# A change to a kernel

A Trainium2 kernel in Tile for eight cores. Each change is traced through the code before it is run; then its result is given, and at the end why.

## The inputs

From the reference program:

~~~python
D_MODEL = 1024
BATCH = 1
SEQ = 1024
DEPTH = 1
GRID_W = 64
CTX_LEN = 256
N_MIXERS = 2
N_MOD = 6
NORM_EPS = 1e-6
NA_HEADS = 16
NA_HEAD_DIM = D_MODEL // NA_HEADS
NA_WIN_H = 8
NA_WIN_W = 16
HY_FILTER_WIDTH = 64
HY_EMB_DIM = 33
HY_BANDS = (HY_EMB_DIM - 1) // 2
HY_SHORT_WIDTH = 3
HY_DECAY_TARGET = 1e-2
HY_SHORT_DECAY_PCT = 0.3
HY_LONG_DECAY_PCT = 1.5
D_FF = 2816
FFN_CONV_WIDTH = 3
kernel_name = 'hybrid_na_hyena_diffusion_block'
~~~

The reference program's inputs, by name, type and shape, before any split over the cores:

~~~text
x: bfloat16 [1, 1024, 1024]
c: bfloat16 [1, 1024]
ctx: bfloat16 [1, 256, 1024]
c_ctx: bfloat16 [1024]
l0_w_mod: bfloat16 [1024, 6144]
l0_b_mod: bfloat16 [6144]
l0_norm1: bfloat16 [1024]
l0_norm2: bfloat16 [1024]
l0_na_w_qkv: bfloat16 [1024, 3072]
l0_na_q_gain: bfloat16 [64]
l0_na_k_gain: bfloat16 [64]
l0_na_rpb: bfloat16 [16, 15, 31]
l0_na_w_o: bfloat16 [1024, 1024]
l0_ffn_w_up: bfloat16 [1024, 5632]
l0_ffn_conv_w: bfloat16 [3, 2816]
l0_ffn_conv_b: bfloat16 [2816]
l0_ffn_w_down: bfloat16 [2816, 1024]
l1_w_mod: bfloat16 [1024, 6144]
l1_b_mod: bfloat16 [6144]
l1_norm1: bfloat16 [1024]
l1_norm2: bfloat16 [1024]
l1_hy_w_in: bfloat16 [1024, 3072]
l1_hy_b_in: bfloat16 [3072]
l1_hy_short_w: bfloat16 [3, 3072]
l1_hy_short_b: bfloat16 [3072]
l1_hy_f_w1: bfloat16 [33, 64]
l1_hy_f_b1: bfloat16 [64]
l1_hy_f_w2: bfloat16 [64, 64]
l1_hy_f_b2: bfloat16 [64]
l1_hy_f_w3: bfloat16 [64, 64]
l1_hy_f_b3: bfloat16 [64]
l1_hy_f_wout: bfloat16 [64, 2048]
l1_hy_f_freq: bfloat16 [64]
l1_hy_d_bias: bfloat16 [1024]
l1_hy_w_out: bfloat16 [1024, 1024]
l1_hy_b_out: bfloat16 [1024]
l1_ffn_w_up: bfloat16 [1024, 5632]
l1_ffn_conv_w: bfloat16 [3, 2816]
l1_ffn_conv_b: bfloat16 [2816]
l1_ffn_w_down: bfloat16 [2816, 1024]
~~~

## The kernel

This version passes the check below. Lines that stand in the diff are not repeated here, as marked.

~~~python
# ... lines 1 to 6 stand in the diff
H16 = mybir.dt.float16
ALU = mybir.AluOpType
AF = mybir.ActivationFunctionType
AX = mybir.AxisListType
ET = mybir.EngineType
G8 = [list(range(8))]
CORES = ("core_a", "core_b", "hbm")
D = 1024
KC0 = [0, 8, 24, 40]
NKC = [23, 31, 31, 24]
KR0 = [0, 4]
NKR = [11, 12]
MSK = {0: 0, 1: 1, 2: 1, 3: 2}
NEG = 1.0e30
EPS = 1e-6
def input_shard_spec():
    return {
        "l0_na_rpb": (CORES, None, None),
        "l0_ffn_conv_w": (None, CORES),
        "l0_ffn_conv_b": (CORES,),
    }
def _masks():
    m = np.zeros((128, 6, 12 * 31), np.float32)
    for g in range(2):
        for q3, j in ((0, 0), (1, 1), (2, 3)):
            nk, nc_ = NKR[g], NKC[j]
            for p in range(128):
                qr = 8 * g + 7 - p // 16
                qc = 16 * j + 15 - p % 16
                r0 = min(max(qr - 4, 0), 8)
                c0 = min(max(qc - 8, 0), 48)
                kr = KR0[g] + np.arange(nk)
                kc = KC0[j] + np.arange(nc_)
                ok = ((kr >= r0) & (kr < r0 + 8))[:, None] & ((kc >= c0) & (kc < c0 + 16))[None, :]
                m[p, g * 3 + q3, : nk * nc_] = np.where(ok, 0.0, NEG).reshape(-1)
    return m.astype(ml_dtypes.bfloat16)
def kernel(tc, ins, outs):
    nc = tc.nc
    import contextlib
    with contextlib.ExitStack() as es:
        cp = es.enter_context(tc.tile_pool(name="const", bufs=1))
        wp = es.enter_context(tc.tile_pool(name="work", bufs=2))
# ... lines 49 to 54 stand in the diff
        def tp_tile():
            return pp.tile([128, 1024], H16, tag="tp", name="tp")
        def s_tile():
            return pp.tile([128, 1024], F32, tag="S", name="S")
        DEP = mybir.DependencyInfo(mybir.DependencyClass.Sync, mybir.DependencyReason.DATA)
        def after(inst, other):
            tc.add_manual_dep(inst.ins, other.ins.name, DEP, reason="prefetch order")
        crow = T([16, 128], BF, "crow")
        identb_d = nc.inline_tensor(np.eye(128).astype(ml_dtypes.bfloat16), name="ident_b")
        identb = T([128, 128], BF, "identb")
        nc.scalar.dma_start(out=crow[0:8, :], in_=ins["c"][0].rearrange("(a b) -> a b", b=128))
        nc.scalar.dma_start(out=crow[8:16, :], in_=ins["c_ctx"][:].rearrange("(a b) -> a b", b=128))
        nc.scalar.dma_start(out=identb[:], in_=identb_d[:])
        wm1 = T([128, 8, 256], BF, "wm1", "wm1")
        nc.sync.dma_start(
            out=wm1[:], in_=ins["l0_w_mod"].rearrange("(k p) f -> p k f", p=128)[:, :, bass.ds(pid * 256, 256)]
        )
        bm1 = T([1, 256], BF, "bm1")
        nc.sync.dma_start(out=bm1[:], in_=ins["l0_b_mod"][bass.ds(pid * 256, 256)].unsqueeze(0))
        vec = T([16, 128], BF, "vec")
        nc.sync.dma_start(out=vec[0:8, :], in_=ins["l0_norm1"][:].rearrange("(a b) -> a b", b=128))
        nc.sync.dma_start(out=vec[8:16, :], in_=ins["l0_norm2"][:].rearrange("(a b) -> a b", b=128))
        xin = T([128, 10, D], BF, "xin", "xin")
        xsrc = ins["x"][0].rearrange("(t p) d -> p t d", p=128)
        for t in range(0, 4, 2):
            nc.sync.dma_start(out=xin[:, t:t + 2, :], in_=xsrc[:, t:t + 2, :])
        wqkv = T([128, 8, 384], BF, "wqkv", "wqkv")
        wq_src = ins["l0_na_w_qkv"].rearrange("(k p) f -> p k f", p=128)
        def load_w(i):
            nc.sync.dma_start(out=wqkv[:, :, i * 128:(i + 1) * 128], in_=wq_src[:, :, bass.ds(pid * 128 + i * 1024, 128)])
        load_w(2)
        for t in range(4, 8, 2):
            nc.sync.dma_start(out=xin[:, t:t + 2, :], in_=xsrc[:, t:t + 2, :])
        idf_d = nc.inline_tensor(np.concatenate([np.eye(128), np.eye(128)[::-1]], axis=1).astype(np.float16), name="ident_h")
        idf = T([128, 256], H16, "idf")
        nc.sync.dma_start(out=idf[:], in_=idf_d[:])
        ident, flip = idf[:, 0:128], idf[:, 128:256]
        load_w(0)
        load_w(1)
        gk = T([2, 128], BF, "gk")
        for i, nm in enumerate(("l0_na_q_gain", "l0_na_k_gain")):
            nc.sync.dma_start(out=gk[i:i + 1, :].rearrange("o (h d) -> o h d", h=2),
                              in_=ins[nm][:].unsqueeze(0).unsqueeze(0).broadcast_to([1, 2, 64]))
        nc.sync.dma_start(out=xin[:, 8:10, :], in_=ins["ctx"][0].rearrange("(t p) d -> p t d", p=128))
        mk_d = nc.inline_tensor(_masks(), name="na_masks")
        mk = T([128, 6, 372], BF, "mk")
        nc.sync.dma_start(out=mk[:], in_=mk_d[:])
        cvr = T([4, 352], BF, "cvr")
        nc.sync.dma_start(out=cvr[0:3, :], in_=ins["l0_ffn_conv_w"][:, :])
        nc.sync.dma_start(out=cvr[3:4, :], in_=ins["l0_ffn_conv_b"][:].unsqueeze(0))
        identf_d = nc.inline_tensor(np.eye(64).astype(np.float32), name="ident_f")
        identf = T([64, 64], F32, "identf")
# ... lines 107 to 112 stand in the diff
        NPAD = 155
        tab = nc.dram_tensor("rpb_tab", [1, 1240], BF)
        nc.gpsimd.dma_start(out=zt[0:1, NPAD:NPAD + 930], in_=ins["l0_na_rpb"].rearrange("h a b -> (h a b)").unsqueeze(0))
        nc.gpsimd.dma_start(out=tab[:, :], in_=zt[:])
        TL = 520
        Tall = T([128, 2, TL], BF, "Tall")
        for h in range(2):
            nc.gpsimd.dma_start(
                out=Tall[:, h, :],
                in_=bass.AP(tensor=tab, offset=NPAD + h * 465 - 132, ap=[[31, 8], [1, 16], [1, TL]]),
            )
        ones = T([128, 1], BF, "ones")
        nc.vector.memset(ones[:], 1.0)
        mhalf = T([128, 1], F32, "mhalf")
        nc.vector.memset(mhalf[:], -0.5)
        epsc = T([128, 1], F32, "epsc")
        nc.vector.memset(epsc[:], EPS)
        onesr = T([1, 2], BF, "onesr")
        nc.vector.memset(onesr[:], 1.0)
        vsb = T([128, 8, 2, 65], H16, "vsb")
        nc.vector.memset(vsb[:], 1.0)
        vctx = T([128, 2, 2, 65], H16, "vctx")
        nc.vector.memset(vctx[:], 1.0)
        Bt = {}
        for g in range(2):
            for q3, j in ((0, 0), (1, 1), (2, 3)):
                for h in range(2):
                    Bt[g, q3, h] = T([128, 256 + NKR[g] * NKC[j]], BF, f"B{g}{q3}{h}")
                    nc.vector.memset(Bt[g, q3, h][:, 0:256], 0.0)
        def rsqrt(out, in_, n):
            nc.scalar.activation(out, in_, AF.Ln, bias=epsc[:, 0:1], scale=1.0 / n)
            nc.scalar.activation(out, out, AF.Exp, scale=-0.5)
        wm2 = T([128, 8, 512], BF, "wm2", "wm2")
        bm2 = T([1, 512], BF, "bm2")
        xo = T([128, D], BF, "xo")
        for i in range(2):
            nc.sync.dma_start(out=wm2[:, 4 * i:4 * i + 4, :], in_=ins["l0_w_mod"].rearrange("(k p) f -> p k f", p=128)[:, 4 * i:4 * i + 4, bass.ds(pid * 512 + 2048, 512)])
        nc.sync.dma_start(out=bm2[:], in_=ins["l0_b_mod"][bass.ds(pid * 512 + 2048, 512)].unsqueeze(0))
        for hf in range(2):
            nc.sync.dma_start(out=xo[hf * 64:(hf + 1) * 64, :], in_=ins["x"][0, bass.ds(pid * 64 + hf * 512, 64), :])
        vps = pp.tile([128, 64], BF, tag="tp", name="vps")
        nc.tensor.transpose(vps[:, 0:16], crow[:], identb[0:16, 0:16])
        craw = T([128, 16], F32, "craw")
        nc.vector.tensor_copy(craw[:], vps[:, 0:16])
        ce = T([128, 16], F32, "ce")
        nc.scalar.activation(ce[:], craw[:], AF.Exp, scale=-1.0)
        nc.vector.tensor_scalar(ce[:], ce[:], 1.0, None, ALU.add)
        nc.vector.reciprocal(ce[:], ce[:])
        sc = T([128, 8, 2], H16, "sc")
        nc.vector.tensor_tensor(sc[:].rearrange("p k c -> p c k"), craw[:].rearrange("p (c k) -> p c k", c=2),
                                ce[:].rearrange("p (c k) -> p c k", c=2), ALU.mult)
        mps = mm_tile()
        for ch in range(2):
            o = mps[:, ch * 2:ch * 2 + 2]
            for k in range(8):
                nc.tensor.matmul(o, wm1[:, k, ch * 128:(ch + 1) * 128], sc[:, k, :], start=(k == 0), stop=False)
            nc.tensor.matmul(o, bm1[0:1, ch * 128:(ch + 1) * 128], onesr[:], start=False, stop=True)
        m1 = T([128, 4], F32, "m1")
        nc.vector.tensor_copy(m1[:], mps[:, 0:4])
        m1all = T([128, 8, 4], F32, "m1all")
        with tc.collective(replica_groups=G8, shared_outs=[m1all[:]], sems=1) as cc:
            (rs,) = cc.sems
            n = cc.remote_dma_broadcast_einops(m1all[:], m1[:], remote_sem=rs, repeat="R p f -> S p R f")
            cc.wait_inc(rs, n, acquire=[m1all[:]])
# ... lines 177 to 192 stand in the diff
        nc.vector.tensor_copy(vecT[:], vps2[:, 0:16])
        N1, N2 = vecT[:, 0:8], vecT[:, 8:16]
        A1 = T([128, 8, 2], F32, "A1")
        SH1 = T([128, 8, 2], H16, "SH1")
        nc.vector.tensor_scalar(A1[:].rearrange("p k c -> p (k c)"), m1all[:, 4:8, :].rearrange("p r f -> p (r f)"), 1.0, None, ALU.add)
        nc.vector.tensor_tensor(A1[:], A1[:], N1.unsqueeze(2).broadcast_to([128, 8, 2]), ALU.mult)
        nc.vector.tensor_copy(SH1[:].rearrange("p k c -> p (k c)"), m1all[:, 0:4, :].rearrange("p r f -> p (r f)"))
        wx = T([128, 8, 384], H16, "wx")
        wc = T([128, 8, 256], H16, "wc")
        for k in range(8):
            nc.vector.tensor_scalar(wx[:, k, 256:384], wqkv[:, k, 256:384], A1[:, k, 0:1], None, ALU.mult)
        brow = [T([128, 384], F32, "brow0"), T([128, 256], F32, "brow1")]
        bcol = T([128, 6], H16, "bcol")
        def bias_cols(chunks):
            ps = mm_tile()
            for i in chunks:
                for k in range(8):
                    nc.tensor.matmul(ps[:, 2 * i:2 * i + 2], wqkv[:, k, i * 128:(i + 1) * 128], SH1[:, k, :], start=(k == 0), stop=(k == 7))
            lo, hi = 2 * chunks[0], 2 * chunks[-1] + 2
            nc.vector.tensor_copy(bcol[:, lo:hi], ps[:, lo:hi])
        def bias_row(c, chunks):
            ps = mm_tile()
            for i in chunks:
                nc.tensor.matmul(ps[:, i * 128:(i + 1) * 128], bcol[:, 2 * i + c:2 * i + c + 1].broadcast_to([128, 128]), ident, start=True, stop=True)
            lo, hi = 128 * chunks[0], 128 * chunks[-1] + 128
            d = 128 * c
# ... lines 219 to 234 stand in the diff
        vs4 = vsb[:].rearrange("p (i e) h d -> p i e (h d)", e=2)
        for j in range(4):
            for u in range(2):
                for e in range(2):
# ... lines 239 to 244 stand in the diff
            n = 128 if i < 2 else 96
            nc.tensor.transpose(gp[0:n, 2 + 4 * i:6 + 4 * i], cvr[:, i * 128:i * 128 + n], identb[0:4, 0:4])
        gT32 = T([128, 14], F32, "gT32")
        nc.vector.memset(gT32[:], 0.0)
        nc.vector.tensor_copy(gT32[:, 0:10], gp[:, 0:10])
        nc.vector.tensor_copy(gT32[0:96, 10:14], gp[0:96, 10:14])
        qkg = T([128, 1], F32, "qkg")
        nc.vector.tensor_tensor(qkg[:], gT32[:, 0:1], gT32[:, 1:2], ALU.mult)
# ... lines 253 to 264 stand in the diff
            off = 132 + (KR0[g] - 8 * g) * 31 + (KC0[j] - 16 * j)
# ... lines 266 to 309 stand in the diff
        wup = T([128, 8, 2, 352], BF, "wup")
        wu_src = ins["l0_ffn_w_up"].rearrange("(k p) f -> p k f", p=128)
        for i in range(2):
            for kk in range(0, 8, 4):
                after(nc.sync.dma_start(out=wup[:, kk:kk + 4, i, :], in_=wu_src[:, kk:kk + 4, bass.ds(pid * 352 + i * 2816, 352)]), last_qk[2])
        wdA = T([128, 3, 3, D], BF, "wdA", "big1")
        wdB = T([128, 3, 3, D], BF, "wdB")
        wdC = T([128, 3, D], BF, "wdC", "wqkv")
        wdD = T([128, 3, D], BF, "wdD")
        wdn = [wdB[:, 0], wdB[:, 1], wdB[:, 2], wdD[:], wdA[:, 0], wdA[:, 1], wdA[:, 2], wdC[:]]
        def load_wdn(s, dep):
            after(nc.sync.dma_start(out=wdn[s][:, 0:2, :], in_=ins["l0_ffn_w_down"][s * 352:s * 352 + 256, :].rearrange("(t p) f -> p t f", p=128)), dep)
            after(nc.sync.dma_start(out=wdn[s][0:96, 2, :], in_=ins["l0_ffn_w_down"][s * 352 + 256:s * 352 + 352, :]), dep)
        for s in range(3):
            load_wdn(s, last_qk[8])
        mps = mm_tile()
        for ch in range(4):
            o = mps[:, ch * 2:ch * 2 + 2]
            for k in range(8):
                nc.tensor.matmul(o, wm2[:, k, ch * 128:(ch + 1) * 128], sc[:, k, :], start=(k == 0), stop=False)
            nc.tensor.matmul(o, bm2[0:1, ch * 128:(ch + 1) * 128], onesr[:], start=False, stop=True)
        m2 = T([128, 4], F32, "m2")
        nc.vector.tensor_copy(m2[:], mps[:, 0:8].rearrange("p (a b) -> p a b", b=2)[:, :, 0])
        m2all = T([128, 32], F32, "m2all")
        with tc.collective(replica_groups=G8, shared_outs=[m2all[:]], sems=1) as cc:
            (rs,) = cc.sems
            n = cc.remote_dma_broadcast_einops(m2all[:].rearrange("p (r f) -> p r f", r=8), m2[:], remote_sem=rs, repeat="R p f -> S p R f")
            cc.wait_inc(rs, n, acquire=[m2all[:]])
        A2 = T([128, 8], F32, "A2")
        nc.vector.tensor_scalar(A2[:], m2all[:, 16:24], 1.0, None, ALU.add)
        nc.vector.tensor_tensor(A2[:], A2[:], N2, ALU.mult)
        G1, SH2, G2 = m2all[:, 0:8], m2all[:, 8:16], m2all[:, 24:32]
        xoT = T([128, 8, 128], BF, "xoT")
        tpb = pp.tile([128, 1024], BF, tag="tp", name="tpb")
        for k in range(8):
            nc.tensor.transpose(tpb[:, k * 128:(k + 1) * 128], xo[:, k * 128:(k + 1) * 128], identb[:])
        nc.vector.tensor_copy(xoT[:], tpb[:].rearrange("p (k r) -> p k r", k=8))
# ... lines 347 to 409 stand in the diff
                n = cc.remote_dma_broadcast_einops(oTr[g][:], oTs[g][:], remote_sem=rs, rearrange="R P S F -> S P R F")
                cc.wait_inc(rs, n, acquire=[oTr[g][:]])
        x1T = [T([128, 8, 64], F32, f"x1T{g}") for g in range(2)]
# ... lines 413 to 439 stand in the diff
                n = cc.remote_dma_broadcast_einops(h2all[g], h2[g][:].rearrange("p k r -> p (k r)"), remote_sem=rs, repeat="R p f -> S p R f")
                cc.wait_inc(rs, n, acquire=[h2all[g]])
        gT = [T([128, 3, 512], BF, f"gT{g}", ("mk", "gT1")[g]) for g in range(2)]
        gTr = [T([128, 8, 3, 64], BF, f"gTr{g}", f"wm{g + 1}") for g in range(2)]
        edge = T([128, 3, 4], F32, "edge")
# ... lines 445 to 480 stand in the diff
            e2 = wp.tile([128, 3], F32, tag="e2", name="e2")
            nc.scalar.activation(e2[:], e[:], AF.Gelu)
            nc.vector.tensor_tensor(gT[0][:, :, 511], e2[:], edge[:, :, 1], ALU.mult)
        def exchange_g(g):
            with tc.collective(replica_groups=G8, shared_outs=[gTr[g][:]], sems=1) as cc:
                (rs,) = cc.sems
                n = cc.remote_dma_broadcast_einops(gTr[g][:], gT[g][:].rearrange("p t (s f) -> p t s f", s=8), remote_sem=rs,
                                                   rearrange="R P t S F -> S P R t F")
# ... lines 489 to 532 stand in the diff
~~~

## The check

Each version is built for the chip and then run in the instruction-level simulator with its race detector on. The run must end, and the outputs must be finite and agree with the reference within bounds. A version can fail by a data race, a semaphore race, a deadlock, NaN or inf, wrong values, a read of memory that it has not written, or a refusal by the build. The simulator fills memory that was never written with NaN and refuses most reads of bytes that still belong to an earlier tile. Tile gives a tile its slot at its first write; tiles of one tag take their slots in the order in which the code first writes them, while other ready work may be reordered; a deadlock over slots is found when the kernel is built.

## Change 1, to the kernel above

~~~diff
--- before.py
+++ after.py
@@ -1,6 +1,6 @@
 import numpy as np
 import ml_dtypes
-from concourse import mybir
+from concourse import act_sets, mybir
 import concourse.bass as bass
 F32 = mybir.dt.float32
 BF = mybir.dt.bfloat16
@@ -49,6 +49,7 @@
         pp = es.enter_context(tc.tile_pool(name="psum", bufs=2, space=bass.MemoryType.PSUM))
         def T(shape, dt, name, tag=None):
             return cp.tile(shape, dt, name=name, tag=tag or name)
+        es.enter_context(tc.manual_schedule(engines={ET.PE, ET.Activation, ET.DVE, ET.SP, ET.Pool}))
         pid = nc.sync.partition_id()
         def mm_tile():
             return pp.tile([128, 512], F32, tag="mm", name="mm")
@@ -107,6 +108,7 @@
         nc.sync.dma_start(out=identf[:], in_=identf_d[:])
         warm = T([128, 1], F32, "warm")
         nc.vector.memset(warm[:], 1.0)
+        nc.scalar.add_instruction(mybir.InstLoadActFuncSet(name=nc.get_next_instruction_name(), act_func_set_id=[a.name for a in act_sets.SETS].index("natural_log_exp_and_others"), engine=ET.Activation, ins=[], outs=[]))
         nc.scalar.activation(warm[:], warm[:], AF.Ln)
         zt = T([1, 1240], BF, "zt")
         nc.vector.memset(zt[:], 0.0)
@@ -177,16 +179,20 @@
         xT = T([128, 8, 1280], BF, "xT", "big1")
         ss = T([128, 10], F32, "ss")
         rstd = T([128, 10], F32, "rstd")
-        for t in range(10):
+        def x_tile(t):
             tp = pp.tile([128, 1024], BF, tag="tp", name="tpx")
             for k in range(8):
                 nc.tensor.transpose(tp[:, k * 128:(k + 1) * 128], xin[:, t, k * 128:(k + 1) * 128], identb[:])
             nc.vector.tensor_copy(xT[:, :, t * 128:(t + 1) * 128], tp[:].rearrange("p (k r) -> p k r", k=8))
+        def x_stat(t):
             junk = wp.tile([128, D], BF, tag="w2", name="junk", bufs=4)
             nc.scalar.activation(junk[:], xin[:, t, :], AF.Square, accum_out=ss[:, t:t + 1])
-            if t in (3, 7, 9):
-                t0 = {3: 0, 7: 4, 9: 8}[t]
-                rsqrt(rstd[:, t0:t + 1], ss[:, t0:t + 1], D)
+        def x_rstd(t0, t1):
+            rsqrt(rstd[:, t0:t1], ss[:, t0:t1], D)
+        for t in range(4):
+            x_tile(t)
+            x_stat(t)
+        x_rstd(0, 4)
         vps2 = pp.tile([128, 64], BF, tag="tp", name="vps2")
         nc.tensor.transpose(vps2[:, 0:16], vec[0:16, :], identb[0:16, 0:16])
         vecT = T([128, 16], F32, "vecT")
@@ -219,16 +225,26 @@
             nc.vector.tensor_copy(brow[c][:, lo - d:hi - d], ps[:, lo:hi])
         bias_cols([2])
         bias_row(0, [2])
-        for t in range(8):
+        def scale_qk(w, t, c, lo):
+            if t % 2 == 0:
+                nc.vector.tensor_scalar(w[:, t, 0:256], wqkv[:, t, lo:lo + 256], A1[:, t, c:c + 1], None, ALU.mult)
+            else:
+                nc.scalar.activation(w[:, t, 0:256], wqkv[:, t, lo:lo + 256], AF.Identity, scale=A1[:, t, c:c + 1])
+        def v_tile(t):
             ps = mm_tile()
             for k in range(8):
                 nc.tensor.matmul(ps[:, 0:128], xT[:, k, t * 128:(t + 1) * 128], wx[:, k, 256:384], start=(k == 0), stop=(k == 7))
             nc.vector.scalar_tensor_tensor(vsb[:, t, :, 0:64], ps[:, 0:128].rearrange("p (h d) -> p h d", h=2), rstd[:, t:t + 1],
                                            brow[0][:, 256:384].rearrange("p (h d) -> p h d", h=2), ALU.mult, ALU.add)
-            if t % 2 == 0:
-                nc.vector.tensor_scalar(wx[:, t, 0:256], wqkv[:, t, 0:256], A1[:, t, 0:1], None, ALU.mult)
-            else:
-                nc.scalar.activation(wx[:, t, 0:256], wqkv[:, t, 0:256], AF.Identity, scale=A1[:, t, 0:1])
+        for t in range(4):
+            x_tile(t + 4)
+            x_stat(t + 4)
+            v_tile(t)
+        x_rstd(4, 8)
+        for t in range(4, 8):
+            v_tile(t)
+        for t in range(8):
+            scale_qk(wx, t, 0, 0)
         bias_cols([0, 1])
         bias_row(0, [0, 1])
         V2 = T([128, 4, 4, 130], H16, "V2")
@@ -239,6 +255,60 @@
                     d0 = (e * 2 + u) * NKC[j]
                     nc.sync.dma_start(out=V2[d0:d0 + NKC[j], :, j, :],
                                       in_=vs4[u * 64 + KC0[j]:u * 64 + KC0[j] + NKC[j], :, e, :])
+        qT = T([128, 2, 4, 8, 16], H16, "qT")
+        kT = T([128, 1280], H16, "kT")
+        ssq = T([128, 10, 4], F32, "ssq")
+        rq = T([128, 10, 4], F32, "rq")
+        last_qk = {}
+        qps = {}
+        def qk_a(t):
+            ps = mm_tile()
+            ctx = t >= 8
+            ns = 2 if ctx else 4
+            ncol = ns * 64
+            w = wc if ctx else wx
+            for k in range(8):
+                nc.tensor.matmul(ps[:, 0:256], xT[:, k, t * 128:(t + 1) * 128], w[:, k, 0:256], start=(k == 0), stop=(k == 7))
+            qp = wp.tile([128, 256], F32, tag="qp", name="qp", bufs=3)
+            qps[t] = qp
+            nc.vector.scalar_tensor_tensor(qp[:, 0:ncol], ps[:, 0:ncol], rstd[:, t:t + 1], brow[1 if ctx else 0][:, 0:ncol], ALU.mult, ALU.add)
+            if ctx:
+                nc.vector.scalar_tensor_tensor(vctx[:, t - 8, :, 0:64], ps[:, 128:256].rearrange("p (h d) -> p h d", h=2), rstd[:, t:t + 1],
+                                               brow[1][:, 128:256].rearrange("p (h d) -> p h d", h=2), ALU.mult, ALU.add)
+            sq = wp.tile([128, 256], F32, tag="sq", name="sq", bufs=2)
+            nc.scalar.activation(sq[:, 0:ncol], qp[:, 0:ncol], AF.Square)
+            return sq
+        def qk_b(t, sq):
+            ns = 2 if t >= 8 else 4
+            nc.vector.tensor_reduce(ssq[:, t, 0:ns], sq[:, 0:ns * 64].rearrange("p (s d) -> p s d", d=64), AX.X, ALU.add)
+            rsqrt(rq[:, t, 0:ns], ssq[:, t, 0:ns], 64)
+        def qk_c(t):
+            ctx = t >= 8
+            ns = 2 if ctx else 4
+            ncol = ns * 64
+            qp = qps[t]
+            qk = wp.tile([128, 256], H16, tag="qk", name="qk")
+            nc.vector.tensor_tensor(qk[:, 0:ncol].rearrange("p (s d) -> p s d", d=64), qp[:, 0:ncol].rearrange("p (s d) -> p s d", d=64),
+                                    rq[:, t, 0:ns].unsqueeze(2).broadcast_to([128, ns, 64]), ALU.mult)
+            tp = tp_tile()
+            if not ctx:
+                nc.tensor.transpose(tp[:, 0:128], qk[:, 0:128], flip)
+                nc.tensor.transpose(tp[:, 128:256], qk[:, 128:256], ident)
+                u0 = 6 - (2 * t) % 8
+                nc.scalar.activation(qT[:, t // 4, :, u0:u0 + 2, :].rearrange("p j u v -> p u j v"),
+                                     tp[:, 0:128].rearrange("p (u j v) -> p u j v", u=2, j=4), AF.Identity, scale=qkg[:, 0:1])
+                last_qk[t] = nc.scalar.copy(kT[:, t * 128:(t + 1) * 128], tp[:, 128:256])
+            else:
+                nc.tensor.transpose(tp[:, 0:128], qk[:, 0:128], ident)
+                last_qk[t] = nc.scalar.copy(kT[:, t * 128:(t + 1) * 128], tp[:, 0:128])
+        def prep_ctx():
+            for t in (8, 9):
+                x_tile(t)
+                x_stat(t)
+            x_rstd(8, 10)
+            for t in range(8):
+                scale_qk(wc, t, 1, 128)
+            bias_row(1, [1, 2])
         gp = pp.tile([128, 64], BF, tag="tp", name="gp")
         nc.tensor.transpose(gp[:, 0:2], gk[:], identb[0:2, 0:2])
         for i in range(3):
@@ -253,12 +323,6 @@
         nc.vector.tensor_scalar(qkg[:], qkg[:], -0.125, None, ALU.mult)
         CW = gT32[:, 2:14].rearrange("p (t w) -> p t w", w=4)
         CB = CW[:, :, 3]
-        for k in range(8):
-            if k % 2 == 0:
-                nc.vector.tensor_scalar(wc[:, k, :], wqkv[:, k, 128:384], A1[:, k, 1:2], None, ALU.mult)
-            else:
-                nc.scalar.activation(wc[:, k, :], wqkv[:, k, 128:384], AF.Identity, scale=A1[:, k, 1:2])
-        bias_row(1, [1, 2])
         for (g, q3, h), b in Bt.items():
             j = (0, 1, 3)[q3]
             n = NKR[g] * NKC[j]
@@ -266,44 +330,17 @@
             src = Tall[:, h, off:off + NKR[g] * 31].rearrange("p (a b) -> p a b", b=31)[:, :, 0:NKC[j]]
             nc.gpsimd.tensor_tensor(b[:, 256:256 + n].rearrange("p (a b) -> p a b", b=NKC[j]),
                                     mk[:, g * 3 + q3, 0:n].rearrange("p (a b) -> p a b", b=NKC[j]), src, ALU.subtract)
-        qT = T([128, 2, 4, 8, 16], H16, "qT")
-        kT = T([128, 1280], H16, "kT")
-        ssq = T([128, 10, 4], F32, "ssq")
-        rq = T([128, 10, 4], F32, "rq")
-        last_qk = {}
-        def qk_tile(t):
-            ps = mm_tile()
-            ctx = t >= 8
-            ns = 2 if ctx else 4
-            ncol = ns * 64
-            w = wc if ctx else wx
-            for k in range(8):
-                nc.tensor.matmul(ps[:, 0:256], xT[:, k, t * 128:(t + 1) * 128], w[:, k, 0:256], start=(k == 0), stop=(k == 7))
-            qp = wp.tile([128, 256], F32, tag="qp", name="qp")
-            nc.vector.scalar_tensor_tensor(qp[:, 0:ncol], ps[:, 0:ncol], rstd[:, t:t + 1], brow[1 if ctx else 0][:, 0:ncol], ALU.mult, ALU.add)
-            if ctx:
-                nc.vector.scalar_tensor_tensor(vctx[:, t - 8, :, 0:64], ps[:, 128:256].rearrange("p (h d) -> p h d", h=2), rstd[:, t:t + 1],
-                                               brow[1][:, 128:256].rearrange("p (h d) -> p h d", h=2), ALU.mult, ALU.add)
-            sq = wp.tile([128, 256], F32, tag="sq", name="sq")
-            nc.scalar.activation(sq[:, 0:ncol], qp[:, 0:ncol], AF.Square)
-            nc.vector.tensor_reduce(ssq[:, t, 0:ns], sq[:, 0:ncol].rearrange("p (s d) -> p s d", d=64), AX.X, ALU.add)
-            rsqrt(rq[:, t, 0:ns], ssq[:, t, 0:ns], 64)
-            qk = wp.tile([128, 256], H16, tag="qk", name="qk")
-            nc.vector.tensor_tensor(qk[:, 0:ncol].rearrange("p (s d) -> p s d", d=64), qp[:, 0:ncol].rearrange("p (s d) -> p s d", d=64),
-                                    rq[:, t, 0:ns].unsqueeze(2).broadcast_to([128, ns, 64]), ALU.mult)
-            tp = tp_tile()
-            if not ctx:
-                nc.tensor.transpose(tp[:, 0:128], qk[:, 0:128], flip[:])
-                nc.tensor.transpose(tp[:, 128:256], qk[:, 128:256], ident[:])
-                u0 = 6 - (2 * t) % 8
-                nc.scalar.activation(qT[:, t // 4, :, u0:u0 + 2, :].rearrange("p j u v -> p u j v"),
-                                     tp[:, 0:128].rearrange("p (u j v) -> p u j v", u=2, j=4), AF.Identity, scale=qkg[:, 0:1])
-                last_qk[t] = nc.scalar.copy(kT[:, t * 128:(t + 1) * 128], tp[:, 128:256])
-            else:
-                nc.tensor.transpose(tp[:, 0:128], qk[:, 0:128], ident[:])
-                last_qk[t] = nc.scalar.copy(kT[:, t * 128:(t + 1) * 128], tp[:, 0:128])
-        for t in (0, 1, 2, 8, 9, 3, 4, 5):
-            qk_tile(t)
+        order = (0, 1, 2, 3, 4, 5, 8, 9, 6, 7)
+        sqs = {}
+        for i in range(len(order) + 3):
+            if i == 2:
+                prep_ctx()
+            if i < len(order):
+                sqs[order[i]] = qk_a(order[i])
+            if 1 <= i < len(order) + 1:
+                qk_b(order[i - 1], sqs[order[i - 1]])
+            if i >= 3:
+                qk_c(order[i - 3])
         wo = T([128, 8, D], BF, "wo", "wo")
         for i in range(4):
             after(nc.sync.dma_start(out=wo[:, 2 * i:2 * i + 2, :], in_=ins["l0_na_w_o"].rearrange("(k p) f -> p k f", p=128)[:, 2 * i:2 * i + 2, :]), last_qk[0])
@@ -347,63 +384,68 @@
         kT3 = kT[:, 0:1024].rearrange("p (r c) -> p r c", c=64)
         oTs = [T([128, 8, 64], H16, f"oTs{g}") for g in range(2)]
         oTr = [T([128, 8, 64], H16, f"oTr{g}") for g in range(2)]
-        def attn(g, j):
-            q3 = MSK[j]
+        units = [(g, j, h) for g in range(2) for j in range(4) for h in range(2)]
+        st = {}
+        def geo(u):
+            g, j, h = units[u]
             nr, ncl = NKR[g], NKC[j]
             n = 256 + nr * ncl
             nb0 = min(nr, 256 // ncl)
             off = 256 - nb0 * ncl
-            S = [s_tile(), s_tile()]
-            for piece in range(3):
-                for h in range(2):
-                    hp = slice(64 * h, 64 * h + 64)
-                    lhs = qT[hp, g, 3 - j, :, :].rearrange("p u v -> p (u v)")
-                    if piece == 0:
-                        rhs, o = kT[hp, 1024:1280], S[h][:, off:off + 256]
-                    elif piece == 1:
-                        rhs = kT3[hp, KR0[g]:KR0[g] + nb0, KC0[j]:KC0[j] + ncl]
-                        o = S[h][:, off + 256:512]
-                    else:
-                        if nr == nb0:
-                            continue
-                        rhs = kT3[hp, KR0[g] + nb0:KR0[g] + nr, KC0[j]:KC0[j] + ncl]
-                        o = S[h][:, 512:512 + (nr - nb0) * ncl]
-                    nc.tensor.matmul(o, lhs, rhs, start=True, stop=True)
-            ops = mm_tile()
-            for h in range(2):
-                sb = wp.tile([128, 640], F32, tag="sb", name="sb", bufs=3)
-                mx = wp.tile([128, 1], F32, tag="mx", name="mx", bufs=4)
-                nc.vector.tensor_tensor_reduce(sb[:, 0:n], S[h][:, off:off + n], Bt[g, q3, h][:], 1.0, 3.0e38, ALU.add, ALU.min, mx[:])
-                P = wp.tile([128, 640], H16, tag="P", name="P", bufs=3)
-                nc.scalar.activation(P[:, 0:n], sb[:, 0:n], AF.Exp, bias=mx[:, 0:1], scale=-1.0)
-                tp = tp_tile()
-                chunks = [(0, 128), (128, 128)]
-                for i in range(3):
-                    w = min(4, nr - 4 * i) * ncl
-                    chunks.append((256 + 4 * i * ncl, w))
-                for ci, (c0, w) in enumerate(chunks):
-                    nc.tensor.transpose(tp[0:w, ci * 128:(ci + 1) * 128], P[:, c0:c0 + w], ident[:])
-                PT = wp.tile([128, 640], H16, tag="PT", name="PT", bufs=3)
-                nc.vector.tensor_copy(PT[:, 0:256], tp[:, 0:256])
-                w = chunks[2][1]
-                nc.vector.tensor_copy(PT[0:w, 256:512], tp[0:w, 256:512])
-                w = chunks[4][1]
-                nc.scalar.copy(PT[0:w, 512:640], tp[0:w, 512:640])
-                o = ops[:, h * 65:(h + 1) * 65]
-                for ci, (c0, w) in enumerate(chunks):
-                    if ci < 2:
-                        rhs = vctx[:, ci, h, :]
-                    else:
-                        rhs = V2[0:w, KR0[g] // 4 + ci - 2, j, h * 65:(h + 1) * 65]
-                    nc.tensor.matmul(o, PT[0:w, ci * 128:(ci + 1) * 128], rhs, start=(ci == 0), stop=(ci == 4))
-            o3 = ops[:, 0:130].rearrange("p (h d) -> p h d", h=2)
-            rc = wp.tile([128, 2, 1], F32, tag="rc", name="rc")
-            nc.vector.reciprocal(rc[:], o3[:, :, 64:65])
-            on = wp.tile([128, 2, 64], H16, tag="on", name="on")
-            nc.vector.tensor_tensor(on[:], o3[:, :, 0:64], rc[:].broadcast_to([128, 2, 64]), ALU.mult)
+            chunks = [(0, 128), (128, 128)]
+            for i in range(3):
+                chunks.append((256 + 4 * i * ncl, min(4, nr - 4 * i) * ncl))
+            return g, j, h, nr, ncl, n, nb0, off, chunks
+        def at_s(u):
+            g, j, h, nr, ncl, n, nb0, off, chunks = geo(u)
+            S = s_tile()
+            hp = slice(64 * h, 64 * h + 64)
+            lhs = qT[hp, g, 3 - j, :, :].rearrange("p u v -> p (u v)")
+            nc.tensor.matmul(S[:, off:off + 256], lhs, kT[hp, 1024:1280], start=True, stop=True)
+            nc.tensor.matmul(S[:, off + 256:512], lhs, kT3[hp, KR0[g]:KR0[g] + nb0, KC0[j]:KC0[j] + ncl], start=True, stop=True)
+            if nr > nb0:
+                nc.tensor.matmul(S[:, 512:512 + (nr - nb0) * ncl], lhs, kT3[hp, KR0[g] + nb0:KR0[g] + nr, KC0[j]:KC0[j] + ncl], start=True, stop=True)
+            sb = wp.tile([128, 640], F32, tag="sb", name="sb", bufs=2)
+            mx = wp.tile([128, 1], F32, tag="mx", name="mx", bufs=4)
+            nc.vector.tensor_tensor_reduce(sb[:, 0:n], S[:, off:off + n], Bt[g, MSK[j], h][:], 1.0, 3.0e38, ALU.add, ALU.min, mx[:])
+            P = wp.tile([128, 640], H16, tag="P", name="P", bufs=3)
+            nc.scalar.activation(P[:, 0:n], sb[:, 0:n], AF.Exp, bias=mx[:, 0:1], scale=-1.0)
+            st[u] = P
+        def at_t(u):
+            g, j, h, nr, ncl, n, nb0, off, chunks = geo(u)
+            P = st[u]
             tp = tp_tile()
-            nc.tensor.transpose(tp[:, 0:128], on[:].rearrange("p h d -> p (h d)"), flip[:])
-            return nc.vector.tensor_copy(oTs[g][:, :, 16 * j:16 * j + 16], tp[:, 0:128].rearrange("p (r c) -> p r c", c=16))
+            for ci, (c0, w) in enumerate(chunks):
+                nc.tensor.transpose(tp[0:w, ci * 128:(ci + 1) * 128], P[:, c0:c0 + w], ident)
+            PT = wp.tile([128, 640], H16, tag="PT", name="PT", bufs=3)
+            nc.vector.tensor_copy(PT[:, 0:256], tp[:, 0:256])
+            w = chunks[2][1]
+            nc.scalar.copy(PT[0:w, 256:512], tp[0:w, 256:512])
+            w = chunks[4][1]
+            nc.vector.tensor_copy(PT[0:w, 512:640], tp[0:w, 512:640])
+            st[u] = PT
+        def at_v(u):
+            g, j, h, nr, ncl, n, nb0, off, chunks = geo(u)
+            PT = st[u]
+            if h == 0:
+                st["o", g, j] = mm_tile()
+            ops = st["o", g, j]
+            o = ops[:, h * 65:(h + 1) * 65]
+            for ci, (c0, w) in enumerate(chunks):
+                rhs = vctx[:, ci, h, :] if ci < 2 else V2[0:w, KR0[g] // 4 + ci - 2, j, h * 65:(h + 1) * 65]
+                nc.tensor.matmul(o, PT[0:w, ci * 128:(ci + 1) * 128], rhs, start=(ci == 0), stop=(ci == 4))
+            if h == 1:
+                o3 = ops[:, 0:130].rearrange("p (h d) -> p h d", h=2)
+                rc = wp.tile([128, 2, 1], F32, tag="rc", name="rc")
+                nc.vector.reciprocal(rc[:], o3[:, :, 64:65])
+                on = wp.tile([128, 2, 64], H16, tag="on", name="on")
+                nc.vector.tensor_tensor(on[:], o3[:, :, 0:64], rc[:].broadcast_to([128, 2, 64]), ALU.mult)
+                st["on", g, j] = on
+        def at_n(u):
+            g, j, h = units[u]
+            tp = tp_tile()
+            nc.tensor.transpose(tp[:, 0:128], st["on", g, j][:].rearrange("p h d -> p (h d)"), flip)
+            nc.scalar.copy(oTs[g][:, :, 16 * j:16 * j + 16], tp[:, 0:128].rearrange("p (r c) -> p r c", c=16))
         def exchange_o(g):
             with tc.collective(replica_groups=G8, shared_outs=[oTr[g][:]], sems=1) as cc:
                 (rs,) = cc.sems
@@ -413,27 +455,32 @@
         h2 = [T([128, 8, 64], H16, f"h2_{g}") for g in range(2)]
         h2t = T([128, 2, 8, 512], H16, "h2t", "xin")
         h2all = [h2t[:, g] for g in range(2)]
-        def oproj(g):
-            ps = mm_tile()
-            ps3 = ps[:].rearrange("p (j r) -> p j r", j=8)
+        def oproj_a(g, half):
+            if half == 0:
+                st["ps", g] = mm_tile()
+                st["sq", g] = wp.tile([128, 8, 64], BF, tag="w2", name="sq2", bufs=4)
+                st["xA", g] = wp.tile([128, 8, 64], F32, tag="w2", name="x1A", bufs=4)
+            ps3 = st["ps", g][:].rearrange("p (j r) -> p j r", j=8)
             x1 = x1T[g]
-            sq = wp.tile([128, 8, 64], BF, tag="w2", name="sq2", bufs=4)
-            x1A = wp.tile([128, 8, 64], F32, tag="w2", name="x1A", bufs=4)
-            for j in range(8):
+            hs = slice(4 * half, 4 * half + 4)
+            for j in range(4 * half, 4 * half + 4):
                 for s in range(8):
                     nc.tensor.matmul(ps3[:, j, :], wo[:, s, j * 128:(j + 1) * 128], oTr[g][:, s, :], start=(s == 0), stop=(s == 7))
                 nc.vector.scalar_tensor_tensor(x1[:, j, :], ps3[:, j, :], G1[:, j:j + 1], xoT[:, j, g * 64:(g + 1) * 64], ALU.mult, ALU.add)
-                nc.scalar.activation(sq[:, j, :], x1[:, j, :], AF.Square)
-                nc.vector.tensor_scalar(x1A[:, j, :], x1[:, j, :], A2[:, j:j + 1], None, ALU.mult)
-            pn = mm_tile()
+            nc.scalar.activation(st["sq", g][:, hs, :], x1[:, hs, :], AF.Square)
+            nc.gpsimd.tensor_tensor(st["xA", g][:, hs, :], x1[:, hs, :], A2[:, hs].unsqueeze(2).broadcast_to([128, 4, 64]), ALU.mult)
+        def oproj_b(g):
+            pn = st["pn", g] = mm_tile()
             for j in range(8):
-                nc.tensor.matmul(pn[0:64, 0:1], sq[:, j, :], ones[:], start=(j == 0), stop=(j == 7))
-            r2 = wp.tile([64, 1], F32, tag="r2", name="r2")
+                nc.tensor.matmul(pn[0:64, 0:1], st["sq", g][:, j, :], ones[:], start=(j == 0), stop=(j == 7))
+            r2 = st["r2", g] = wp.tile([64, 1], F32, tag="r2", name="r2")
             nc.vector.tensor_scalar(r2[:], pn[0:64, 0:1], 1.0 / D, EPS, ALU.mult, ALU.add)
             nc.gpsimd.tensor_tensor(r2[:], r2[:], mhalf[0:64, 0:1], ALU.pow)
-            nc.tensor.matmul(pn[:, 64:128], r2[:, 0:1].broadcast_to([64, 128]), identf[:], start=True, stop=True)
+        def oproj_c(g):
+            pn = st["pn", g]
+            nc.tensor.matmul(pn[:, 64:128], st["r2", g][:, 0:1].broadcast_to([64, 128]), identf[:], start=True, stop=True)
             xr = wp.tile([128, 8, 64], F32, tag="w2", name="xr", bufs=4)
-            nc.vector.tensor_tensor(xr[:], x1A[:], pn[:, 64:128].unsqueeze(1).broadcast_to([128, 8, 64]), ALU.mult)
+            nc.vector.tensor_tensor(xr[:], st["xA", g][:], pn[:, 64:128].unsqueeze(1).broadcast_to([128, 8, 64]), ALU.mult)
             nc.vector.tensor_tensor(h2[g][:], xr[:], SH2.unsqueeze(2).broadcast_to([128, 8, 64]), ALU.add)
             with tc.collective(replica_groups=G8, shared_outs=[h2all[g]], sems=1) as cc:
                 (rs,) = cc.sems
@@ -445,36 +492,39 @@
         nc.gpsimd.memset(edge[:], 0.0)
         for g in range(2):
             nc.gpsimd.memset(gT[g][:, 2, :], 0.0)
-        def up(g, pre):
-            pre = iter(pre)
+        def up(g, t):
             hv = h2all[g].rearrange("p s (k r) -> p s k r", k=8)
+            n = 128 if t < 2 else 96
+            ps = s_tile()
+            pg, pa = ps[0:n, 0:512], ps[0:n, 512:1024]
+            for i, o in ((1, pg), (0, pa)):
+                for k in range(8):
+                    nc.tensor.matmul(o, wup[:, k, i, t * 128:t * 128 + n], hv[:, :, k, :], start=(k == 0), stop=(k == 7))
+            tt = wp.tile([128, 512], F32, tag="w2", name="tt", bufs=4)
+            tv = tt[0:n, :]
+            first = nc.scalar.activation(tv, pg, AF.Identity, bias=CB[0:n, t:t + 1], scale=CW[0:n, t, 1:2])
+            nc.vector.scalar_tensor_tensor(tv[:, 1:512], pg[:, 0:511], CW[0:n, t, 0:1], tv[:, 1:512], ALU.mult, ALU.add)
+            nc.vector.scalar_tensor_tensor(tv[:, 0:511], pg[:, 1:512], CW[0:n, t, 2:3], tv[:, 0:511], ALU.mult, ALU.add)
+            if g == 0:
+                nc.vector.tensor_copy(edge[0:n, t, 0:1], tv[:, 511:512])
+                nc.vector.tensor_copy(edge[0:n, t, 1:2], pa[:, 511:512])
+                nc.vector.tensor_copy(edge[0:n, t, 2:3], pg[:, 511:512])
+            else:
+                nc.vector.scalar_tensor_tensor(tv[:, 0:1], edge[0:n, t, 2:3], CW[0:n, t, 0:1], tv[:, 0:1], ALU.mult, ALU.add)
+            ge = wp.tile([128, 512], F32, tag="w2", name="ge", bufs=4)
+            nc.scalar.activation(ge[0:n, :], tv, AF.Gelu)
+            m = 511 if g == 0 else 512
+            nc.vector.tensor_tensor(gT[g][0:n, t, 0:m], pa[:, 0:m], ge[0:n, 0:m], ALU.mult)
+            return first
+        def up_edge():
+            hv = h2all[1].rearrange("p s (k r) -> p s k r", k=8)
+            pe = mm_tile()
             for t in range(3):
                 n = 128 if t < 2 else 96
-                ps = s_tile()
-                pg, pa = ps[0:n, 0:512], ps[0:n, 512:1024]
-                for i, o in ((1, pg), (0, pa)):
-                    for k in range(8):
-                        nc.tensor.matmul(o, wup[:, k, i, t * 128:t * 128 + n], hv[:, :, k, :], start=(k == 0), stop=(k == 7))
-                tt = wp.tile([128, 512], F32, tag="w2", name="tt", bufs=4)
-                tv = tt[0:n, :]
-                first = nc.scalar.activation(tv, pg, AF.Identity, bias=CB[0:n, t:t + 1], scale=CW[0:n, t, 1:2])
-                nc.vector.scalar_tensor_tensor(tv[:, 1:512], pg[:, 0:511], CW[0:n, t, 0:1], tv[:, 1:512], ALU.mult, ALU.add)
-                nc.vector.scalar_tensor_tensor(tv[:, 0:511], pg[:, 1:512], CW[0:n, t, 2:3], tv[:, 0:511], ALU.mult, ALU.add)
-                if g == 0:
-                    nc.vector.tensor_copy(edge[0:n, t, 0:1], tv[:, 511:512])
-                    nc.vector.tensor_copy(edge[0:n, t, 1:2], pa[:, 511:512])
-                    nc.vector.tensor_copy(edge[0:n, t, 2:3], pg[:, 511:512])
-                else:
-                    nc.vector.tensor_copy(edge[0:n, t, 3:4], pg[:, 0:1])
-                    nc.vector.scalar_tensor_tensor(tv[:, 0:1], edge[0:n, t, 2:3], CW[0:n, t, 0:1], tv[:, 0:1], ALU.mult, ALU.add)
-                ge = wp.tile([128, 512], F32, tag="w2", name="ge", bufs=4)
-                nc.scalar.activation(ge[0:n, :], tv, AF.Gelu)
-                s = next(pre, None)
-                if s is not None:
-                    load_wdn(s, first)
-                m = 511 if g == 0 else 512
-                nc.vector.tensor_tensor(gT[g][0:n, t, 0:m], pa[:, 0:m], ge[0:n, 0:m], ALU.mult)
-        def fix_edge():
+                for k in range(8):
+                    nc.tensor.matmul(pe[0:n, t:t + 1], wup[:, k, 1, t * 128:t * 128 + n], hv[:, 0, k, 0:1], start=(k == 0), stop=(k == 7))
+            nc.vector.tensor_copy(edge[:, 0:2, 3], pe[:, 0:2])
+            nc.vector.tensor_copy(edge[0:96, 2, 3:4], pe[0:96, 2:3])
             e = wp.tile([128, 3], F32, tag="e", name="e")
             nc.vector.tensor_tensor(e[:], edge[:, :, 3], CW[:, :, 2], ALU.mult)
             nc.vector.tensor_tensor(e[:], e[:], edge[:, :, 0], ALU.add)
@@ -489,44 +539,73 @@
                 cc.wait_inc(rs, n, acquire=[gTr[g][:]])
         fin = [T([64, D], BF, f"fin{g}", ("xo", "Tall")[g]) for g in range(2)]
         finr = [T([64, 8, D], BF, f"finr{g}", ("wo", "xin")[g]) for g in range(2)]
-        def down(g):
+        def down(g, parts):
             ps = mm_tile()
             ps3 = ps[:].rearrange("p (j r) -> p j r", j=8)
-            for j in range(8):
-                for s in range(8):
-                    for t in range(3):
-                        n = 128 if t < 2 else 96
-                        nc.tensor.matmul(ps3[:, j, :], wdn[s][0:n, t, j * 128:(j + 1) * 128], gTr[g][0:n, s, t, :],
-                                         start=(s == 0 and t == 0), stop=(s == 7 and t == 2))
-            od = wp.tile([128, 8, 64], F32, tag="w2", name="od", bufs=4)
-            nc.vector.tensor_tensor(od[:], ps3, G2.unsqueeze(2).broadcast_to([128, 8, 64]), ALU.mult)
-            ob = wp.tile([128, 8, 64], BF, tag="w2", name="ob", bufs=4)
-            nc.vector.tensor_tensor(ob[:], od[:], x1T[g][:], ALU.add)
-            tp = pp.tile([64, 1024], BF, tag="tp", name="tpo")
-            for j in range(8):
-                nc.tensor.transpose(tp[:, j * 128:(j + 1) * 128], ob[:, j, :], identb[:])
-            nc.vector.tensor_copy(fin[g][:, 0:512], tp[:, 0:512])
-            nc.scalar.copy(fin[g][:, 512:1024], tp[:, 512:1024])
-            with tc.collective(replica_groups=G8, shared_outs=[finr[g][:]], sems=1) as cc:
-                (rs,) = cc.sems
-                n = cc.remote_dma_broadcast_einops(finr[g][:], fin[g][:], remote_sem=rs, repeat="R p f -> S p R f")
-                cc.wait_inc(rs, n, acquire=[finr[g][:]])
-            nc.sync.dma_start(out=outs[0][0, g * 512:(g + 1) * 512, :].rearrange("(s p) d -> p s d", p=64), in_=finr[g][:])
-        for j in range(4):
-            attn(0, j)
-            if j == 1:
-                qk_tile(6)
-                qk_tile(7)
-        exchange_o(0)
-        for j in range(4):
-            attn(1, j)
-        oproj(0)
+            nj = 8 // parts
+            for pt in range(parts):
+                j0 = pt * nj
+                js = slice(j0, j0 + nj)
+                for j in range(j0, j0 + nj):
+                    for s in range(8):
+                        for t in range(3):
+                            n = 128 if t < 2 else 96
+                            nc.tensor.matmul(ps3[:, j, :], wdn[s][0:n, t, j * 128:(j + 1) * 128], gTr[g][0:n, s, t, :],
+                                             start=(s == 0 and t == 0), stop=(s == 7 and t == 2))
+                od = wp.tile([128, nj, 64], F32, tag="w2", name="od", bufs=4)
+                nc.vector.tensor_tensor(od[:], ps3[:, js, :], G2[:, js].unsqueeze(2).broadcast_to([128, nj, 64]), ALU.mult)
+                ob = wp.tile([128, nj, 64], BF, tag="w2", name="ob", bufs=4)
+                nc.vector.tensor_tensor(ob[:], od[:], x1T[g][:, js, :], ALU.add)
+                w = nj * 128
+                tp = pp.tile([64, 1024], BF, tag="tp", name="tpo")
+                for j in range(nj):
+                    nc.tensor.transpose(tp[:, j * 128:(j + 1) * 128], ob[:, j, :], identb[:])
+                c0 = j0 * 128
+                fs = fin[g][:, c0:c0 + w]
+                nc.vector.tensor_copy(fs[:, 0:w // 2], tp[:, 0:w // 2])
+                nc.scalar.copy(fs[:, w // 2:w], tp[:, w // 2:w])
+                fr = finr[g][:, :, c0:c0 + w] if parts == 1 else finr[g][:].rearrange("p s (a d) -> p (s a) d", a=parts)[:, pt * 8:pt * 8 + 8, :]
+                with tc.collective(replica_groups=G8, shared_outs=[fr], sems=1) as cc:
+                    (rs,) = cc.sems
+                    n = cc.remote_dma_broadcast_einops(fr, fs, remote_sem=rs, repeat="R p f -> S p R f")
+                    cc.wait_inc(rs, n, acquire=[fr])
+                nc.sync.dma_start(out=outs[0][0, g * 512:(g + 1) * 512, c0:c0 + w].rearrange("(s p) d -> p s d", p=64), in_=fr)
+        N = len(units)
+        for i in range(N + 4):
+            if i < N:
+                at_s(i)
+            if 0 <= i - 2 < N:
+                at_t(i - 2)
+            if 0 <= i - 3 < N:
+                at_v(i - 3)
+            u = i - 4
+            if 0 <= u < N and units[u][2] == 1:
+                at_n(u)
+            if i == 11:
+                exchange_o(0)
+            if i == 14:
+                oproj_a(0, 0)
+            if i == 15:
+                oproj_a(0, 1)
+            if i == 16:
+                oproj_b(0)
+            if i == 17:
+                oproj_c(0)
         exchange_o(1)
-        up(0, range(3, 6))
-        oproj(1)
-        up(1, range(6, 8))
-        fix_edge()
+        up(0, 0)
+        oproj_a(1, 0)
+        oproj_a(1, 1)
+        up(0, 1)
+        oproj_b(1)
+        oproj_c(1)
+        up(0, 2)
+        up_edge()
         exchange_g(0)
+        first = up(1, 0)
+        for s in range(3, 8):
+            load_wdn(s, first)
+        up(1, 1)
+        up(1, 2)
         exchange_g(1)
-        down(0)
-        down(1)
+        down(0, 1)
+        down(1, 2)
~~~

### Trace

1. Hunks in order.
- Import: `act_sets`.
- `tc.manual_schedule(engines={ET.PE, ET.Activation, ET.DVE, ET.SP, ET.Pool})` is entered ahead of all instructions.
- An explicit `InstLoadActFuncSet` on Activation, before the first `AF.Ln`.
- The x loop becomes `x_tile`, `x_stat`, `x_rstd` (tags tp, w2; `xT`, `ss`, `rstd`). Only tiles 0 to 3 are done first.
- V work becomes `v_tile` (tag mm, `vsb`). `scale_qk` fills `wx` columns 0 to 256.
- `qk_tile` is split into `qk_a`, `qk_b`, `qk_c`. Tag qp has 3 bufs, sq 2, qk the pool's 2. `prep_ctx` builds tiles 8 and 9, `wc` and `brow[1]`.
- The old `wc` loop and `bias_row(1, [1, 2])` move into `prep_ctx`.
- A skewed loop over `order` drives the three stages.
- Attention becomes `at_s`, `at_t`, `at_v`, `at_n` over 16 units (tags S, sb 2, mx 4, P 3, tp, PT 3, mm, rc, on).
- `oproj` becomes a, b, c (mm, w2 with 4 bufs, r2); one multiply moves to Pool.
- `up` is per t; `up_edge` computes the edge column by its own matmuls.
- `down(g, parts)` sends in pieces; a new driver loop closes the kernel.

2. PSUM space. mm and tp are 2 KiB each at 2 bufs, S is 4 KiB at 2 bufs: 2 + 2 + 4 = 8 banks. The Trainium skill's PSUM page gives 8 banks per partition, so the total is exact and unchanged.

3. Values ahead of their readers in the early part. `v_tile(0)` to `v_tile(3)` read `rstd[:, 0:4]`, written by `x_rstd(0, 4)`; tiles 4 to 7 follow `x_rstd(4, 8)`. Each reads `brow[0][:, 256:384]`, filled by `bias_row(0, [2])`. `qk_a` reads `wx[:, k, 0:256]` after all eight `scale_qk(wx, t, 0, 0)`. For context, `prep_ctx` runs at i = 2 and `qk_a(8)` at i = 6; `bias_row(1, [1, 2])` reads bcol columns written by `bias_cols([2])` and `bias_cols([0, 1])`. `qkg` is finished above the loop. No unwritten read here.

4. Order under the new scope. The listed engines include DVE, PE and Activation, and the code now hand-interleaves stages. A manual schedule over those engines takes each one's instructions in the order written. Can every slot wait then be met by something written earlier? Each tag needs its maximum number of live tiles counted at the moment of a first write.

5. Tag sq, 2 bufs. `qk_a` of trip i writes sq(i); `qk_b` of trip i reads sq(i-1). When sq(2) is first written, sq(0) has had its last read in trip 1. Live are sq(1) and sq(2): two. This closes.

6. Tag qp, 3 bufs. `qp = wp.tile([128, 256], F32, tag="qp", name="qp", bufs=3)` is first written by `nc.vector.scalar_tensor_tensor(qp[:, 0:ncol], ps[:, 0:ncol], ...)` in `qk_a`. Its last read is in `qk_c`: `nc.vector.tensor_tensor(qk[:, 0:ncol]..., qp[:, 0:ncol]..., rq...)`. Loop body order is `qk_a(order[i])`, then `qk_b(order[i - 1], ...)`, then `if i >= 3: qk_c(order[i - 3])`.
- i = 0: qp for tile 0, slot 1 of 3.
- i = 1: qp for tile 1, slot 2; `qk_b(0)` reads sq, not qp.
- i = 2: qp for tile 2, slot 3; `qk_b(1)`. No `qk_c` has run.
- i = 3: `qk_a(3)` must write a fourth qp. Tiles 0, 1, 2 all still await their reads in `qk_c`. The earliest of those, `qk_c(0)`, stands later in this same trip.

7. Does any other line free a qp early? `qps[t] = qp` keeps the handle, and the only qp readers are the Square in `qk_a` and the multiply in `qk_c`. So the slot of tile 0 returns only after the DVE multiply of `qk_c(0)`. The DVE write for tile 3 waits for it, and both are DVE instructions, the waiting one written first. The manual scope takes DVE's instructions in the order written, so the later multiply cannot pass it. With DVE order fixed, the wait can never be met: a cycle of slot release and program order.

8. Could reordering rescue it? Without the manual scope, `qk_c(0)`'s multiply is ready once `rq` is, and could be placed ahead of the fourth qp write. The scope names `ET.DVE`, and it covers the whole kernel, so that freedom is removed. Its definition is not printed; the reading as code order follows from the name and from the hand skew.

9. Attention tags on the same count. P, 3 bufs: `at_s(i)` writes P(i), `at_t(i-2)` reads P(i-2) afterwards; three live, exactly enough. PT: written at i-2, read at i-3's turn, two live of 3. S and sb are consumed inside `at_s`. mm: at i = 14, `at_v(11)` finishes its ops tile before `oproj_a(0, 0)` opens `ps`; at i = 15 unit 12 opens the other; at i = 16 `at_v(13)` has closed it before `pn`. Two suffice.

10. w2, 4 bufs: `sq2` and `x1A` of half 1 plus `tt` and `ge` of `up(0, 1)` make four; `xr` comes after those two are read. Closes. The Pool multiply into `st["xA", g]` has SBUF operands only, so the rule against GpSimd touching PSUM is kept.

11. Output pieces: for `down(1, 2)`, `finr[1]` viewed as 16 blocks of 512 gives blocks 0 to 7 and 8 to 15, which do not overlap. `up_edge` copies PSUM on DVE for 128 or 96 rows, matching what the matmuls write. Nothing wrong found.

12. Weighing. The only fault found is the fourth qp tile at i = 3, where three slots are all held until a DVE instruction that stands behind the waiter. It depends on no timing once the order is fixed, and a slot cycle is met at the build, before any value exists. The forecast is a deadlock; the remaining doubt is whether the manual scope really pins DVE to code order.

Verdict before the run: it deadlocks (chance of passing: 6 in 100).

### Result

The version deadlocked.

~~~text
concourse.bass_interp.DeadlockException: Deadlock detected!
Tile qp_618 (needed by I-619, InstTensorScalarPtr from kernel.py::274) is waiting for a slot of tag 'qp' (without tag= or offset=, a tile's tag is its name) of pool 'work' (bufs=3); all of that tag's slots are held by qp_535, qp_548, qp_602.
If the tiles on a line above must be live at the same time, raise bufs= for their tag or give some of them another tag.
Core 0, ins I-621, InstActivation from kernel.py::279 deadlocked waiting for instruction I-619, InstTensorScalarPtr from kernel.py::274 to complete in instruction I-621
Core 0, ins I-622, InstTensorReduce from kernel.py::283 deadlocked waiting for instruction I-619, InstTensorScalarPtr from kernel.py::274 to start in instruction I-622
Core 0, ins I-623, InstActivation from kernel.py::145 deadlocked waiting for instruction I-622, InstTensorReduce from kernel.py::283 to complete in instruction I-623
Core 0, ins I-623, InstActivation from kernel.py::145 deadlocked waiting for instruction I-621, InstActivation from kernel.py::279 to start in instruction I-623
Core 0, ins I-624, InstActivation from kernel.py::146 deadlocked waiting for instruction I-623, InstActivation from kernel.py::145 to complete in instruction I-624
Core 0, ins I-626, InstTensorTensor from kernel.py::291 deadlocked waiting for instruction I-622, InstTensorReduce from kernel.py::283 to start in instruction I-626
Core 0, ins I-628, InstMatmult from kernel.py::295 deadlocked waiting for instruction I-626, InstTensorTensor from kernel.py::291 to complete in instruction I-628
Core 0, ins I-629, InstMatmult from kernel.py::296 deadlocked waiting for instruction I-626, InstTensorTensor from kernel.py::291 to complete in instruction I-629
Core 0, ins I-629, InstMatmult from kernel.py::296 deadlocked waiting for instruction I-628, InstMatmult from kernel.py::295 to start in instruction I-629
Core 0, ins I-630, InstActivation from kernel.py::298 deadlocked waiting for
~~~

## Trying a fix

Step 6 found this fault: `qp_618`, needed by I-619 on line 274, is the qp of `qk_a(3)`, and `qp_535`, `qp_548` and `qp_602` are those of tiles 0, 1 and 2. I-626 on line 291 is the multiply of `qk_c(0)`. The skew needs four bufs.

~~~diff
--- before.py
+++ after.py
@@ -270,5 +270,5 @@
             for k in range(8):
                 nc.tensor.matmul(ps[:, 0:256], xT[:, k, t * 128:(t + 1) * 128], w[:, k, 0:256], start=(k == 0), stop=(k == 7))
-            qp = wp.tile([128, 256], F32, tag="qp", name="qp", bufs=3)
+            qp = wp.tile([128, 256], F32, tag="qp", name="qp", bufs=4)
             qps[t] = qp
             nc.vector.scalar_tensor_tensor(qp[:, 0:ncol], ps[:, 0:ncol], rstd[:, t:t + 1], brow[1 if ctx else 0][:, 0:ncol], ALU.mult, ALU.add)
~~~

Trip 3 then has a fourth slot, and `qk_c(0)` frees one before trip 4 asks for it; four is the maximum throughout. SBUF should fit: against the passing kernel qp grows by two slots, 2048 bytes per partition, while sb loses one of 2560. The counts of mm, tp, S and w2 close in the driver loop. The remaining risk is a race or slot wait in the later collectives that this deadlock hid. Chance of passing: 84 in 100.

The patched version passed the check.

The run confirms that the patch cures the fault: with four slots the build completes and no second fault shows in the collectives that the deadlock hid. It was not run on a chip. The three-stage skew stays whole; the price is one more `qp` slot, 1024 bytes per partition. The pass bears out that SBUF fits, though it does not prove each slot count apart. No other printed place needs mending.

## Why change 1 failed

The rule that decides the case is that a tile gets its slot at its first write and gives it back after its last access, read or write; under a fixed engine order that access must not stand behind a write that needs the slot. The message gives the wait for a slot, and the code gives the order. Before the change, `qk_tile` wrote and last read its `qp` within one call, so the pool's two slots were enough.

On a chip. The build stops while the instructions are being ordered, so no program exists and nothing reaches a chip.

The trace in hindsight. The forecast of a deadlock was right, and step 6 decided it.

Step 10 is false in "`sq2` and `x1A` of half 1": both are opened under `if half == 0:`, for group g = 1 by `oproj_a(1, 0)`. If its "those two" means `sq2` and `x1A`, that is false for `x1A`, which the multiply that first writes `xr` reads; the slot for `xr` then comes from `sq2`, `tt` or `ge`, all read by then. Its count of four still stands.

Steps 4 and 8 rested on the name of `manual_schedule`, whose definition is not printed, and on the skew written by hand. The result supports that reading: the later DVE instructions each wait for an earlier one to start. The patched version, changed in one line, is consistent with the counts of steps 9 and 10, which named no second fault.

To carry over. When a loop is skewed into stages under a fixed engine order, count for each tag the tiles between first write and last access, the new one included. A distance of three trips, with one new tile a trip and the write ahead of the read on the same engine, needs four buffers.
